# A change to a kernel

A Trainium2 kernel in raw Bass. Each change is traced through the code before it is run; then its result is given, and at the end why.

## The inputs

From the reference program:

~~~python
D_MODEL = 1024
BATCH = 1
SEQ = 1024
DEPTH = 1
DEC_BATCH = 8
DEC_SEQ = 8
PAST_LEN = 512
PAGE_SIZE = 128
DIFF_HEADS = 8
DIFF_HEAD_DIM = 64
DIFF_V_DIM = 2 * DIFF_HEAD_DIM
ROT_DIM = DIFF_HEAD_DIM // 4
ROPE_THETA = 500000.0
Q_BLOCK = 128
RET_HEADS = 4
RET_KEY_DIM = 256
RET_VALUE_DIM = 512
RET_THETA = 10000.0
RET_CHUNK = 128
FFN_HIDDEN = ((8 * D_MODEL // 3 + 255) // 256) * 256
NORM_EPS = 1e-5
NEG_INF = -1e30
DIFF_QK_W = DIFF_HEADS * 2 * DIFF_HEAD_DIM
DIFF_V_W = DIFF_HEADS * DIFF_V_DIM
RET_QK_W = RET_HEADS * RET_KEY_DIM
RET_V_W = RET_HEADS * RET_VALUE_DIM
IN_WIDTHS = (DIFF_QK_W, DIFF_QK_W, DIFF_V_W, RET_QK_W, RET_QK_W, RET_V_W, RET_V_W, D_MODEL, D_MODEL)
IN_W = sum(IN_WIDTHS)
kernel_name = "hybrid_diffattn_retention_decode_step"
F32 = jnp.float32
_drawn_inputs = setup_inputs
def setup_inputs(seed: int = 0) -> dict:
    key = jax.random.key(seed)
    ks = jax.random.split(key, 24)
    n_pages = PAST_LEN // PAGE_SIZE
    n_used = DEC_BATCH * n_pages
    n_phys = n_used + n_used // 4
    page_table = jax.random.permutation(ks[0], n_phys)[:n_used].reshape(DEC_BATCH, n_pages).astype(jnp.int32)
    def nrm(k, shape, scale):
        return scale * jax.random.normal(k, shape, F32)
    return {
        "x_prompt": nrm(ks[1], (BATCH, SEQ, D_MODEL), 1.0),
        "x_sample": nrm(ks[2], (DEC_BATCH, DEC_SEQ, D_MODEL), 1.0),
        "cache_k": nrm(ks[3], (DEPTH, n_phys, PAGE_SIZE, DIFF_HEADS, 2, DIFF_HEAD_DIM), 1.0),
        "cache_v": nrm(ks[4], (DEPTH, n_phys, PAGE_SIZE, DIFF_HEADS, DIFF_V_DIM), 1.0),
        "state_ret": nrm(ks[5], (DEPTH, DEC_BATCH, RET_HEADS, RET_KEY_DIM, RET_VALUE_DIM), 0.5),
        "page_table": page_table,
        "norm_mix_g": 1.0 + nrm(ks[6], (DEPTH, D_MODEL), 0.02),
        "w_in": nrm(ks[7], (DEPTH, D_MODEL, IN_W), D_MODEL ** -0.5),
        "b_gate": nrm(ks[8], (DEPTH, 2 * D_MODEL), 0.02),
        "lambda_q1": nrm(ks[9], (DEPTH, DIFF_HEAD_DIM), 0.1),
        "lambda_k1": nrm(ks[10], (DEPTH, DIFF_HEAD_DIM), 0.1),
        "lambda_q2": nrm(ks[11], (DEPTH, DIFF_HEAD_DIM), 0.1),
        "lambda_k2": nrm(ks[12], (DEPTH, DIFF_HEAD_DIM), 0.1),
        "subln_g": 1.0 + nrm(ks[13], (DEPTH, DIFF_V_DIM), 0.02),
        "w_pa": nrm(ks[14], (DEPTH, DIFF_V_W, D_MODEL), DIFF_V_W ** -0.5),
        "w_pb": nrm(ks[15], (DEPTH, RET_V_W, D_MODEL), RET_V_W ** -0.5),
        "w_o": nrm(ks[16], (DEPTH, D_MODEL, D_MODEL), D_MODEL ** -0.5),
        "norm_ffn_g": 1.0 + nrm(ks[17], (DEPTH, D_MODEL), 0.02),
        "w_gu": nrm(ks[18], (DEPTH, D_MODEL, 2 * FFN_HIDDEN), D_MODEL ** -0.5),
        "w_down": nrm(ks[19], (DEPTH, FFN_HIDDEN, D_MODEL), FFN_HIDDEN ** -0.5),
        "norm_final_g": 1.0 + nrm(ks[20], (D_MODEL,), 0.02),
    }
def setup_inputs(seed=0):
    import zlib
    import numpy as np
    out = dict(_drawn_inputs(seed))
    spreads = {}
    factors = {'b_gate': 8.0,
     'lambda_q1': 8.0,
     'lambda_k1': 8.0,
     'subln_g': 6.538,
     'norm_ffn_g': 4.284,
     'norm_final_g': 2.957}
    for name, (base, spread) in spreads.items():
        noise = np.random.default_rng([zlib.crc32(name.encode()), seed]).standard_normal(out[name].shape)
        drawn = base * np.exp(spread * noise) if base else spread * noise
        out[name] = __import__('jax').numpy.asarray(drawn.astype(out[name].dtype))
    for name, factor in factors.items():
        out[name] = (out[name] * factor).astype(out[name].dtype)
    return out
~~~

## The kernel

This version passes the check below. Parts that the changes do not touch are left out, as marked.

~~~python
import math
from contextlib import ExitStack
import numpy as np
import concourse.bass as bass
from concourse import mybir
F = mybir.dt.float32
R = mybir.dt.float32r
I32 = mybir.dt.int32
BF = mybir.dt.bfloat16
ALU = mybir.AluOpType
ACT = mybir.ActivationFunctionType
AX = mybir.AxisListType
D = 1024
TP = 1024
DB, DS = 8, 8
TS = DB * DS
T = TP + TS
NT = TP // 128 + 1
SAMPLE = NT - 1
KD = D // 128
# ... lines 21 to 23 left out
DH, DHD, DV = 8, 64, 128
# ... lines 25 to 28 left out
NEG = -1e30
EPS = 1e-5
LAM_INIT = 0.8 - 0.6 * math.exp(-0.3 * 0)
WN = 512
N_TM = 14
N_FM = 8
N_GU = FFN // 256
DOWN_K = [8, 8, 6]
CHUNKS = [(0, 384), (384, 384), (768, 320)]
RING = 6
# ... lines 39 to 41 left out
W_TM, W_FM = 0, N_TM
W_PA = W_FM + N_FM
W_PB = W_PA + 2
W_O = W_PB + 4
W_GU = W_O + 2
W_DN = W_GU + N_GU
N_W = W_DN + 2 * len(DOWN_K)
W_NK = [KD] * W_DN + [k for k in DOWN_K for _ in range(2)]
# ... lines 50 to 59 left out
    return sum(len(OPERANDS[plain(m)]) for m in range(n)) + (OPERANDS[plain(n)].index(name) if name else 0)
def v_step(n, name):
    return sum(len(V_STEPS[plain(m)]) for m in range(n)) + V_STEPS[plain(n)].index(name) + 1
# ... lines 63 to 68 stand in the diff
    return TS if t == SAMPLE else 128
def banks_before(w):
    n = 0
    for v in range(w):
        if v == W_GU:
            n += 2 * NT
        n += 0 if W_GU <= v < W_DN else NT if v < W_FM or W_O <= v < W_GU or v >= W_DN else 12
    return n + (2 * NT if w == W_GU else 0)
class Count:
# ... lines 78 to 85 left out
    def value(self):
        return self.n if self.i is None else self.i * self.per + self.n
# ... lines 88 to 92 left out
def hybrid_layer(nc, x_prompt, x_sample, cache_k, cache_v, state_ret, page_table, norm_mix_g, w_in, b_gate,
                 lambda_q1, lambda_k1, lambda_q2, lambda_k2, subln_g, w_pa, w_pb, w_o, norm_ffn_g, w_gu,
                 w_down, norm_final_g, c_ident, c_rope_diff, c_rope_ret, c_causal, c_comb,
# ... lines 96 to 98 left out
    sb = lambda name, shape, dt=F, st=ctx: st.enter_context(nc.sbuf_tensor(name, shape, dt))
# ... lines 100 to 105 left out
    ident = sb("ident", [128, 128])
    gain = sb("gain", [128, T])
    rope_diff = sb("rope_diff", [128, NT, 2, 16])
    stage = [sb(f"stage{h}", [128, KD // 2, WN]) for h in range(2)]
    w_h = [sb(f"w_h{s}", [128, KD, WN], R) for s in range(2)]
    w_l = [sb(f"w_l{s}", [128, KD, WN], R) for s in range(2)]
    edge = sb("edge", [128, 3328])
    bias = sb("bias", [128, 16])
    ss = sb("ss", [128, NT])
    rstd = sb("rstd", [128, NT])
    newton = sb("newton", [128, NT])
    ones = sb("ones", [128, 1])
# ... lines 118 to 136 left out
    xt_h1, xt_l1, xs_hl1, acc1 = activations(1, st)
    st.close()
    st = ExitStack()
    xt_h2, xt_l2, xs_hl2, acc2 = activations(2, st)
    st.close()
    x_rows = acc1[:, :].rearrange("p (t d) -> p t d", d=D)
# ... lines 143 to 145 left out
    stage_loaded = [sem("stage_loaded0"), sem("stage_loaded1")]
    ones_set = sem("ones_set")
# ... lines 148 to 150 left out
    w_high = sem("w_high")
    w_split = sem("w_split")
    bank_full = sem("bank_full")
    mix_full, mix_free = sem("mix_full"), sem("mix_free")
    bank_free = sem("bank_free")
    x_loaded = [sem(f"x_loaded{i}") for i in range(3)]
    const_loaded = sem("const_loaded")
    ident_loaded = sem("ident_loaded")
    gain_loaded = sem("gain_loaded")
    dve_step = sem("dve_step")
    norm_sems = {n: {k: sem(f"{k}_{n}") for k in ("squares", "variance", "deviation", "scaled", "high")
                     if (n, k) != ("final", "high")} for n in ("mix", "ffn", "final")}
# ... lines 163 to 170 left out
    def w_source(w):
        if w < W_PA:
            return w_in[0].rearrange("(k p) n -> p k n", p=128)[:, :, w * WN:(w + 1) * WN]
        if w < W_PB:
            return w_pa[0].rearrange("(k p) n -> p k n", p=128)[:, :, (w - W_PA) * WN:(w - W_PA + 1) * WN]
        if w < W_O:
            half, n = divmod(w - W_PB, 2)
            return w_pb[0].rearrange("(k p) n -> p k n", p=128)[:, half * KD:(half + 1) * KD, n * WN:(n + 1) * WN]
        if w < W_GU:
            return w_o[0].rearrange("(k p) n -> p k n", p=128)[:, :, (w - W_O) * WN:(w - W_O + 1) * WN]
        chunk, n = divmod(w - W_DN, 2)
        k0 = sum(DOWN_K[:chunk])
        return w_down[0].rearrange("(k p) n -> p k n", p=128)[:, k0:k0 + DOWN_K[chunk], n * WN:(n + 1) * WN]
    def load_half(sp, src, h, nk=KD):
        lo, hi = 4 * h, min(4 * h + 4, nk)
        mid = (lo + hi) // 2
        for a, b in ((lo, mid), (mid, hi)):
            sp.dma_start(stage[h][:, a - lo:b - lo, :], src[:, a:b, :]).then_inc(stage_loaded[h], 16)
    def load_w_half(sp, w, h):
# ... lines 190 to 196 stand in the diff
            load_w_half(sp, w, h)
    def load_w_in(sp, i, w):
# ... lines 199 to 209 stand in the diff
        for h in range(2):
            for u in range(2):
                sp.dma_start(stage[h][:, :, 256 * u + 128 * (n % 2):256 * u + 128 * (n % 2) + 128],
                             src[:, 4 * h:4 * h + 4, u * FFN + n * 128:u * FFN + (n + 1) * 128]).then_inc(
                                 stage_loaded[n % 2], 16)
    def gpsimd_program(pool):
        def split(w, s, nk=KD, used=None, beat=None, done=None, no=None, loaded=None):
            if used is not None:
                pool.wait_ge(bank_full, used)
            if done is not None:
                pool.wait_ge(op_done, done)
            no, loaded = (w, w * 32) if no is None else (no, loaded)
            for h in range(2):
                lo, hi = 4 * h, min(4 * h + 4, nk)
                pairs = [(k, k + 1) for k in range(lo, hi)]
                pool.wait_ge(stage_loaded[h], loaded + 32)
                for a, b in pairs:
                    src = stage[h][:, a - lo:b - lo, :]
                    if beat is not None:
                        pool.wait_ge(mix_ready, beat + (8 * h + a - lo) * 13 // 16 + 1)
# ... lines 230 to 236 stand in the diff
                    last = nc.gpsimd.tensor_tensor(w_l[s][:, a:b, :], stage[h][:, a - lo:b - lo, :],
                                                   w_h[s][:, a:b, :].bitcast(F), ALU.subtract)
                last.then_inc(w_split, 1)
# ... lines 240 to 247 stand in the diff
                assert banks_before(v + 1) - banks_before(v - 1) == step or v + 2 >= w0 + 2 * n
                assert banks_before(v - 1) == banks_before(w0 - 1) + (v - w0) // 2 * step
                assert banks_before(v) == banks_before(w0) + (v - w0) // 2 * step
            with pool.Fori(0, n) as i:
                split(i * 2 + w0, w0 % 2, used=i * step + banks_before(w0 - 1))
                split(i * 2 + (w0 + 1), (w0 + 1) % 2, used=i * step + banks_before(w0))
        split_loop(2, 4)
        for w in range(W_VR, W_FM + 2):
            i = w - W_VR - 1
            split(w, w % 2, used=banks_before(w - 1), beat=max(0, 16 * i - 2) if 0 <= i < 4 else None)
        split_loop(16, 4)
        for w in range(W_PB, W_GU):
            split(w, w % 2, used=banks_before(w - 1))
        for n in range(PAIRS):
            for name in OPERANDS[plain(n)]:
                o = operand(n, name)
                pool.wait_ge(op_high, o + 1)
                nc.gpsimd.tensor_tensor(op_l(o), op_source(n, name), op_h(o).bitcast(F), ALU.subtract).then_inc(op_split, 1)
        for w in range(W_DN, N_W):
            first = {W_DN: operand(PAIRS - 1), W_DN + 1: N_OPERANDS}
            split(w, w % 2, W_NK[w], used=None if w in first else banks_before(w - 1), done=first.get(w),
                  no=tile_no(w), loaded=32 * W_GU + 64 * N_GU + 32 * (w - W_DN))
    def act_square(act, tag, src, t):
        p, squares = rows(t), norm_sems[tag]["squares"]
        if t:
            act.wait_ge(squares, t)
        nc.scalar.activation(edge[0:p, 2176:3200], src[0:p, t, :], ACT.Square,
                             accum_out=ss[0:p, t:t + 1]).then_inc(squares, 1)
    def act_deviation(act, tag, t):
        p, s = rows(t), norm_sems[tag]
        act.wait_ge(s["variance"], t + 1)
        nc.scalar.activation(rstd[0:p, t:t + 1], ss[0:p, t:t + 1], ACT.Sqrt).then_inc(s["deviation"], 1)
    def dve_rstd(dve, tag, t):
        p, s = rows(t), norm_sems[tag]
        v, y, z = ss[0:p, t:t + 1], rstd[0:p, t:t + 1], newton[0:p, t:t + 1]
        dve.wait_ge(s["squares"], t + 1)
        nc.vector.tensor_scalar(v, v, 1.0 / D, EPS, ALU.mult, ALU.add).then_inc(s["variance"], 1)
        dve.wait_ge(s["deviation"], t + 1)
        dstep.done(nc.vector.reciprocal(y, y))
        dstep.wait(dve)
        dstep.done(nc.vector.scalar_tensor_tensor(z, y, v, y, ALU.mult, ALU.mult))
        dstep.wait(dve)
        dstep.done(nc.vector.tensor_scalar(z, z, -0.5, 1.5, ALU.mult, ALU.add))
        dstep.wait(dve)
        dstep.done(nc.vector.tensor_tensor(y, y, z, ALU.mult))
        dstep.wait(dve)
# ... lines 294 to 297 left out
    def dve_scale_tile(dve, tag, src, t, place=None):
        p, s = rows(t), norm_sems[tag]
        if place is not None and t >= 2:
            dve.wait_ge(bank_full, place(1) + 1)
        nc.vector.scalar_tensor_tensor(scaled_rows(tag, t), src[0:p, t, :], rstd[0:p, t:t + 1], gain[0:p, 0:D], ALU.mult,
                                       ALU.mult).then_inc(s["scaled"], 1)
    def pe_norm_tile(pe, tag, t, place):
        p, (full, free, bank) = rows(t), norm_banks[tag]
        pe.wait_ge(norm_sems[tag]["scaled"], t + 1)
        for b in range(2):
            g = place(b)
            pe.wait_ge(free, g + 1)
            for k in range(4):
                last = nc.tensor.transpose(psum[:, bank(g), 128 * k:128 * k + p],
                                           scaled_rows(tag, t)[:, (4 * b + k) * 128:(4 * b + k + 1) * 128], ident[0:p, 0:p])
            last.then_inc(full, 1)
    def transposed(tag, g, t):
        return psum[:, norm_banks[tag][2](g), :].rearrange("p (k n) -> p k n", k=4)[:, :, 0:rows(t)]
    def act_high_tile(act, tag, t, place, xh, xs):
        for b in range(2):
            g = place(b)
            act.wait_ge(norm_banks[tag][0], g + 1)
            if t == SAMPLE:
                nc.scalar.copy(xs[:, 4 * b:4 * b + 4, 0:TS], transposed(tag, g, t))
            nc.scalar.copy(xh[:, 4 * b:4 * b + 4, t * 128:t * 128 + rows(t)],
                           transposed(tag, g, t)).then_inc(norm_sems[tag]["high"], 1)
    def dve_low_tile(dve, tag, t, place, xh, xl, xs):
        for b in range(2):
            g = place(b)
            dve.wait_ge(norm_sems[tag]["high"], 2 * t + b + 1)
            ks = slice(4 * b, 4 * b + 4)
            high = xh[:, ks, t * 128:t * 128 + rows(t)].bitcast(F)
            if t == SAMPLE:
# ... lines 331 to 345 stand in the diff
                at = slice(t * 128, t * 128 + 128)
                if t == SAMPLE:
                    passes = ((xs[:, k, :], w_h), (xs[:, k, :], w_l))
                else:
                    passes = ((xh[:, k, at], w_h), (xl[:, k, at], w_h), (xh[:, k, at], w_l))
                for n, (x, w) in enumerate(passes):
                    last = nc.tensor.matmul(psum[:, bank, :], x, w[s][:, k, :], start=k == 0 and n == 0,
                                            stop=k == nk - 1 and n == len(passes) - 1)
            last.then_inc(bank_full, 1)
            if behind is not None:
                behind(t)
    def pe_feature_tile(pe, xh, xl, s, split, g, order=range(4), free=None, ready=None, beside=None):
        for j, m in enumerate(order):
            for c in range(3):
                count, bank = g(3 * j + c)
                if c == 0:
                    pe.wait_ge(bank_free, count + 3)
            for k in range(KD):
                if beside is not None:
                    beside(j, k)
                if j == 0 and k % 4 == 0:
                    pe.wait_ge(w_split, split + k // 4)
                if j == 0 and ready is not None:
                    pe.wait_ge(*ready(k))
                for n, (w, x) in enumerate(((w_h, xh), (w_h, xl), (w_l, xh))):
                    for c, (a, width) in enumerate(CHUNKS):
                        ins = nc.tensor.matmul(psum[:, g(3 * j + c)[1], 0:width], w[s][:, k, m * 128:(m + 1) * 128],
                                               x[:, k, a:a + width], start=k == 0 and n == 0,
                                               stop=k == KD - 1 and n == 2)
                        if k == KD - 1 and n == 2:
                            ins.then_inc(bank_full, 1)
                if free is not None and j == 3 and k < KD - 1:
# ... lines 378 to 402 stand in the diff
            sp.sem_inc(stored[s], 16)
        sp.wait_ge(mix_full, 2 * NT)
# ... lines 405 to 411 stand in the diff
                sp.wait_ge(roped, n_roped)
            if n_raw is not None:
                sp.wait_ge(raw_ready, n_raw)
# ... lines 415 to 437 left out
    G_TM = 0
    def pe_project(pe):
        pe.wait_ge(ident_loaded, 16)
# ... lines 441 to 468 stand in the diff
                t, g = u % NT, G_TM + u
                act.wait_ge(bank_full, i * (2 * NT) + (g + 1))
                act.wait_ge(stored[u % 3], i * (16 * 6) + 16 * (u // 3 + 1))
                slot = edge[0:rows(t), u % 3 * WN:(u % 3 + 1) * WN]
                nc.scalar.copy(slot, psum[0:rows(t), g % RING, :]).then_inc(raw_ready, 1)
                if t == SAMPLE:
                    act.wait_ge(raw_ready, i * (2 * NT) + (u + 1))
                    nc.scalar.copy(edge[0:TS, 2560:3072], psum[TS:2 * TS, g % RING, :]).then_inc(half_ready, 1)
# ... lines 477 to 483 left out
        act_gates(act)
    dstep = Count(dve_step)
# ... lines 486 to 498 stand in the diff
            dve.wait_ge(half_ready, n_half)
            return nc.vector.tensor_tensor(p, p, edge[0:TS, 2560:3072], ALU.add)
        def rotate_diff(u):
            p, t = rows(u % NT), u % NT
            slot = edge[0:p, u % 3 * WN:(u % 3 + 1) * WN].rearrange("p (g d) -> p g d", d=DHD)
# ... lines 504 to 521 left out
                    rotate(u)
                dstep.end(n)
        def copies(first, n):
# ... lines 525 to 531 stand in the diff
        dve_kr_decode(dve)
        dve_vr_attention(dve)
        dve.wait_ge(roped, 8 * NT + 6)
# ... lines 535 to 549 left out
    mix = att_view(TP)
    mix_t = att_view(TP)
    k_t = [att_view(HALF) for _ in range(3)]
    k_t = [k_t[1], k_t[2], k_t[0]]
    q_t = [att_view(HALF) for _ in range(2)]
    v_in = [att_view(HALF).rearrange("p (b d) -> p b d", d=DV) for _ in range(3)]
# ... lines 556 to 564 stand in the diff
    att_const = sem("att_const")
    lam_step = sem("lam_step")
    mask_ready = sem("mask_ready")
# ... lines 568 to 584 left out
    for h in range(DH):
        X_AT[h * NQ], X_AT[h * NQ + 1] = ("K", 2 * h + 1), ("Q", 2 * h + 1)
        if h:
            X_AT[h * NQ + 2] = ("O", 2 * h - 1)
        if h + 1 < DH:
            X_AT[h * NQ + 3], X_AT[h * NQ + 4] = ("Q", 2 * h + 2), ("K", 2 * h + 2)
        X_AT[h * NQ + 6] = ("O", 2 * h)
    X_LAST = ("O", 2 * DH - 1)
    X_ORDER = [("K", 0), ("Q", 0)] + [X_AT[n] for n in range(STEPS) if n in X_AT] + [X_LAST]
    X_LOADS = [x for x in X_ORDER if x[0] != "O"]
# ... lines 595 to 611 left out
    def sp_att_constants(sp):
        sp.dma_start(causal, c_causal).then_inc(att_const, 16)
        for n, v in enumerate((lambda_q1, lambda_q2, lambda_k1, lambda_k2)):
            sp.dma_start(lam_in[:, n, :], v[0].partition_broadcast(128)).then_inc(att_const, 16)
        with nc.allow_non_contiguous_dma(reason="one gain a partition"):
            sp.dma_start(sub_gain[:, :], subln_g[0].rearrange("(p o) -> p o", o=1)).then_inc(att_const, 16)
# ... lines 618 to 686 left out
    def pe_vr_attention(pe):
# ... lines 688 to 751 left out
        pe.wait_ge(mask_ready, 2)
        scores(0)
        project(AHEAD - 7)
        for n in range(STEPS):
            before, behind = groups_in(n)
# ... lines 757 to 766 left out
    def act_vr_attention(act):
# ... lines 768 to 775 left out
        def keys(x):
            act.wait_ge(x_full, x_index(x) + 1)
            nc.scalar.copy(k_t[x[1] % 3], psum[:, XB, :]).then_inc(x_read, 1)
        def out_rows(n):
            qb, half = n % NQ, n // 4
            act.wait_ge(out_full, n + 1)
            if n % 4 == 0 and half >= 2:
                act.wait_ge(x_full, x_index(("O", half - 2)) + 1)
# ... lines 784 to 794 left out
        for n in range(STEPS):
# ... lines 796 to 807 left out
            if n == 1:
                act.wait_ge(s_norm, 3)
                nc.scalar.activation(o_square, o_square, ACT.Sqrt).then_inc(s_norm, 1)
# ... lines 811 to 816 left out
    def act_att_constants(act):
        act.wait_ge(att_const, 96)
        nc.scalar.copy(causal_b, causal).then_inc(mask_ready, 1)
        nc.scalar.copy(ident_b, ident[:, :]).then_inc(mask_ready, 1)
        act.wait_ge(lam_step, 1)
        nc.scalar.activation(lam_exp[:, :], lam_sum[:, :], ACT.Exp).then_inc(lam_step, 1)
    def dve_att_constants(dve):
        dve.wait_ge(att_const, 96)
        dstep.done(nc.vector.tensor_tensor(lam_prod, lam_in[:, 0:2, :], lam_in[:, 2:4, :], ALU.mult))
        dstep.wait(dve)
        nc.vector.tensor_reduce(lam_sum[:, :], lam_prod, AX.X, ALU.add).then_inc(lam_step, 1)
    def dve_lambda(dve):
        dve.wait_ge(lam_step, 2)
# ... lines 830 to 834 left out
    def dve_vr_attention(dve):
# ... lines 836 to 854 left out
        def queries(x):
            dve.wait_ge(x_full, x_index(x) + 1)
            nc.vector.tensor_scalar(q_t[x[1] % 2], psum[:, XB, :], DHD ** -0.5, None, ALU.mult).then_inc(x_read, 1)
# ... lines 858 to 971 left out
    class Beside:
# ... lines 973 to 975 left out
        def to(self, kg):
            while self.at is not None and self.at < kg:
                self.at = next(self.steps, None)
    def pe_token_groups(pe, w0):
        for u in range(VR_UNITS):
            w, t, g = w0 + u // NT, u % NT, NT * w0 + u
            if u >= 2 or w0 != W_KR:
# ... lines 983 to 989 stand in the diff
                else:
                    passes = ((xt_h1[:, k, at], w_h), (xt_l1[:, k, at], w_h), (xt_h1[:, k, at], w_l))
# ... lines 992 to 997 left out
    def act_token_unit(act, w0, u):
# ... lines 999 to 1001 left out
        nc.scalar.copy(edge[0:rows(t), u % 3 * WN:(u % 3 + 1) * WN],
                       psum[0:rows(t), VB + u % 2, :]).then_inc(raw_ready, 1)
        act.wait_ge(raw_ready, g + 1)
        if t == SAMPLE:
            act.wait_ge(roped, 4 * NT + 2 + u // NT * NT if w0 == W_KR else 8 * NT + 2 + u // NT)
            nc.scalar.copy(edge[0:TS, 2560:3072], psum[TS:2 * TS, VB + u % 2, :]).then_inc(half_ready, 1)
            act.wait_ge(half_ready, w0 + u // NT + 1)
        act.sem_inc(bank_free, 1)
    def sp_kr_decode(sp):
# ... lines 1011 to 1038 left out
            load_rope(u)
        for s in range(3):
            sp.wait_ge(stored[s], 16 * (1 + G_KR // 3))
# ... lines 1042 to 1049 stand in the diff
        for s in range(DB):
            at = dec_kg(s)
            if s == 0:
# ... lines 1053 to 1072 left out
    def pe_kr_decode(pe):
# ... lines 1074 to 1134 left out
        pe.wait_ge(bank_free, RING + G_KR)
# ... lines 1136 to 1158 left out
    def act_kr_decode(act):
# ... lines 1160 to 1163 left out
        def page(s, p):
            for e in range(2):
                act.wait_ge(page_full, 8 * s + 2 * p + e + 1)
                act.wait_ge(half_scored, max(8 * s + 2 * p + e - 1, 0))
                nc.scalar.copy(page_t[e], psum[:, PT_ + e, :]).then_inc(page_ready, 1)
        act.wait_ge(new_full, 1)
        nc.scalar.copy(k_new_t, psum[:, 0, :].rearrange("p (h t) -> p h t", h=DH)).then_inc(new_t_ready[0], 1)
        beside = Beside(unit_steps())
        for s in range(DB):
# ... lines 1173 to 1185 left out
            nc.scalar.copy(s_mix_t[0:DS, NPG, :], psum[0:DS, BM, NPG * TS:(NPG + 1) * TS]).then_inc(s_mix_ready, 1)
# ... lines 1187 to 1189 left out
            nc.scalar.copy(o_rows, psum[:, BQ, 0:256]).then_inc(s_rows_ready, 1)
# ... lines 1191 to 1541 left out
    def pe_gates(pe):
        def sample_piece(row, x):
# ... lines 1544 to 1583 left out
            if (m, x) == (7, 4):
                pe.wait_ge(nn_ready, i + 1)
                pe.wait_ge(ns_ready, 2 * DB * (i + 1))
                for v in range(VT):
                    last = nc.tensor.transpose(psum[:, BN, v * 128:(v + 1) * 128], nr_rows[:, v * 128:(v + 1) * 128],
                                               ident[:, :])
                last.then_inc(nrr_full, 1)
        def last_row():
            row = ROWS - 1
            w, m, s = W_FM + row // 4, row % 4, row // 4 % 2
            for k in range(KD):
                for c, (a, width) in enumerate(CHUNKS):
# ... lines 1596 to 1598 left out
                    elif k == 0:
                        pe.wait_ge(bank_free, RING + G_FM + gate_holder(q) + 1)
                    sample_piece(row, 3 * k + c)
                    for n, (wt, x) in enumerate(((w_h, xt_h1), (w_h, xt_l1), (w_l, xt_h1))):
# ... lines 1603 to 1609 left out
        def gate_groups():
            for q in range(3 * ROWS - 3):
# ... lines 1612 to 1616 left out
                    pe.wait_ge(x_read, len(X_ORDER))
                else:
                    pe.wait_ge(bank_free, RING + G_FM + q - 1)
# ... lines 1620 to 1626 stand in the diff
                    if k == KD - 1:
                        last.then_inc(bank_full, 1)
                    yield
# ... lines 1630 to 1634 left out
        def transposes(c):
            pe.wait_ge(rc_loaded, 32 * (c + 1))
            pe.wait_ge(pt_ready, c)
            for x, a in ((rq_in, 0), (rk_in, KT)):
                for k in range(KT):
                    last = nc.tensor.transpose(psum[:, BT, (a + k) * 128:(a + k + 1) * 128], x[:, k * 128:(k + 1) * 128],
                                               ident[:, :])
# ... lines 1642 to 1697 left out
    def act_gates(act):
        def sample_piece(row, x):
            g, r = divmod(row, 4)
            i, m = divmod(row, 8)
            if (m, x) == (0, 14):
                act.wait_ge(nt_full, i + 1)
                nc.scalar.copy(nqk_t, psum[:, BN, 0:2 * KT * TS].rearrange("p (k n) -> p k n", n=TS)).then_inc(nt_read, 1)
# ... lines 1705 to 1709 left out
            if (m, x) == (1, 9):
                act.wait_ge(nr_full, 2 * i + 1)
                act.wait_ge(nrr_full, i)
                nc.scalar.copy(nr_rows, psum[:, BA, :]).then_inc(nr_read, 1)
# ... lines 1714 to 1716 left out
        def unit(q):
# ... lines 1718 to 1731 left out
            else:
# ... lines 1733 to 1739 left out
                if c == 2:
                    act.wait_ge(bank_free, RING + G_FM + q + 1)
# ... lines 1742 to 1756 left out
        def chunk_t(c):
            act.wait_ge(rt_full, c + 1)
            act.wait_ge(ro_full, c)
            nc.scalar.copy(qk_t, psum[:, BT, :].rearrange("p (k n) -> p k n", n=128)).then_inc(rt_read, 1)
# ... lines 1761 to 1984 left out
    G_M, G_O, G_O1 = banks_before(W_PA), banks_before(W_O), banks_before(W_O) + NT
# ... lines 1986 to 1991 left out
    def o1_place(*what):
        return G_O1 + O1_ORDER.index(what)
# ... lines 1994 to 2012 left out
    def act_refill(act, q, k):
# ... lines 2014 to 2018 left out
        if q < N_MERGE:
            act.wait_ge(xin_loaded[n % 3], 16 * (n // 3 + 1))
            nc.scalar.copy(xt_h2[:, k, :], refill_source(q, n)).then_inc(xh_ready, 1)
        else:
            act.wait_ge(merged, (N_MERGE - 1) * UNITS + k + 1)
            nc.scalar.copy(xs_hl2[:, k, 0:TS], m_t[:, k, TP:T])
            nc.scalar.copy(xt_h2[:, k, 0:TP], m_t[:, k, 0:TP]).then_inc(xh_ready, 1)
    def dve_refill(dve, q, k):
        n = q * KD + k
        dve.wait_ge(xh_ready, n + 1)
        if q < N_MERGE:
            nc.vector.tensor_tensor(xt_l2[:, k, :], refill_source(q, n), xt_h2[:, k, :].bitcast(F),
                                    ALU.subtract).then_inc(xt_ready, 1)
        else:
            nc.vector.tensor_tensor(xs_hl2[:, k, TS:2 * TS], m_t[:, k, TP:T], xs_hl2[:, k, 0:TS].bitcast(F), ALU.subtract)
            nc.vector.tensor_tensor(xt_l2[:, k, 0:TP], m_t[:, k, 0:TP], xt_h2[:, k, 0:TP].bitcast(F),
                                    ALU.subtract).then_inc(xt_ready, 1)
    def sp_finish(sp):
# ... lines 2037 to 2057 left out
        for t in range(NT):
            sp.dma_start(h_rows[0:rows(t), t, :], token_rows(x_prompt, x_sample, t)).then_inc(x_loaded[x_group(t)], 16)
# ... lines 2060 to 2078 left out
        for t in range(NT):
            sp.dma_start(h_rows[0:rows(t), t, :], h_keep[t * 128:t * 128 + rows(t), :]).then_inc(x_loaded[x_group(t)], 16)
        def load_h(c, t):
            n, nk, k0 = c * NT + t, DOWN_K[c], sum(DOWN_K[:c])
            if n >= 2:
                sp.wait_ge(xt_ready, (N_MERGE + 1) * KD + n - 1)
            sp.dma_start(edge[:, XIN[n % 2]:XIN[n % 2] + nk * rows(t)].rearrange("p (k n) -> p k n", k=nk),
                         h_t[k0 * 128:(k0 + nk) * 128, t * 128:t * 128 + rows(t)].rearrange(
# ... lines 2087 to 2099 left out
        for c in range(1, len(DOWN_K)):
# ... lines 2101 to 2104 left out
            if c + 1 < len(DOWN_K):
# ... lines 2106 to 2109 left out
        for s in range(2):
            sp.wait_ge(a_stored[s], 16 * DH)
        sp.wait_ge(copied, 16 * 4 * NT)
# ... lines 2113 to 2128 stand in the diff
        pe.wait_ge(bank_free, RING + G_GU)
        def plain_pair(n):
            for block, names in enumerate((("A11", "A12"), ("A21", "A22"))):
                if n:
                    pe.wait_ge(v_done, v_step(n - 1, "g" if block == 0 and plain(n - 1) else "h" if plain(n - 1) else "c12"))
                for k in range(KD):
# ... lines 2135 to 2137 left out
                    for i, (w, x) in enumerate(((op_h, xt_h2), (op_h, xt_l2), (op_l, xt_h2))):
# ... lines 2139 to 2143 left out
        def product(n, name, x):
            o, no = operand(n, name), fast_no(n, name)
            if no >= 4:
                m, j = divmod(no - 4, 7)
                pe.wait_ge(v_done, v_step(FRONT + m, READ_BY[OPERANDS[False][j]]))
            elif no < 3:
                pe.wait_ge(v_done, v_step(FRONT - 1, "g" if no == 0 else "h"))
            pe.wait_ge(op_split, o + 1)
            for c in range(2):
                at = slice(HC * c, HC * (c + 1))
                for k in range(4):
                    for i, (w, low) in enumerate(((op_h, False), (op_h, True), (op_l, False))):
                        last = nc.tensor.matmul(psum[:, 2 * (no % 4) + c, 0:HC], w(o)[:, k, :], x_piece(x, k, low)[:, at],
# ... lines 2157 to 2174 left out
        def last_pair_read(t):
            if t == 3:
                pe.wait_ge(v_done, v_step(PAIRS - 1, "h"))
# ... lines 2178 to 2184 stand in the diff
        act.wait_ge(bank_full, g + 1)
        nc.scalar.copy(edge[0:TS, 2560:3072], psum[TS:2 * TS, g % RING, :]).then_inc(half_ready, 1)
        act.wait_ge(half_ready, n)
    def act_finish(act):
# ... lines 2189 to 2191 left out
        act_half(act, G_O + SAMPLE, N_TM + 1)
        def high_operand(q):
            made = op_after(q)
            if made is None:
# ... lines 2196 to 2200 left out
            if name[0] == "A":
                act.wait_ge(stage_loaded[n % 2], stage_loads(n))
            else:
                act.wait_ge(sums_ready, 2 * (n - FRONT) + (2 if name == "S4" else 1))
            nc.scalar.copy(op_h(o), op_source(n, name)).then_inc(op_high, 1)
        def high_sums(k):
            act.wait_ge(t_step, 3 * k + 1)
            for t in range(1, 5):
                last = nc.scalar.copy(t_piece(t, k, False), t_sum(t, k))
            last.then_inc(t_step, 1)
        for t in range(NT + 2):
            if t == SAMPLE:
                act.wait_ge(norm_sems["ffn"]["squares"], t)
                act_half(act, o1_place("O", t), N_TM + 2)
            if 1 <= t <= NT:
                act_deviation(act, "ffn", t - 1)
            if t < NT:
                act.wait_ge(bank_free, RING + o1_place("O", t) + 1)
# ... lines 2219 to 2221 left out
            if 1 <= t <= SLOTS:
                if t == 1:
                    act.wait_ge(bank_full, G_O + NT)
# ... lines 2225 to 2232 left out
        def first_product(n):
            act.wait_ge(op_done, operand(n, "A11") + 1)
            act.wait_ge(v_done, v_step(n - 1, "h" if plain(n - 1) else "g2"))
            nc.scalar.copy(halves(part_a), both(n, "A11")).then_inc(s_done, 1)
# ... lines 2237 to 2257 left out
        def high(c, t):
            n, nk = c * NT + t, DOWN_K[c]
# ... lines 2260 to 2265 left out
            nc.scalar.copy(dst, edge[:, XIN[n % 2]:XIN[n % 2] + nk * rows(t)].rearrange("p (k n) -> p k n", k=nk)).then_inc(
# ... lines 2267 to 2269 left out
        for w in range(W_DN, N_W):
# ... lines 2271 to 2275 left out
            if w == N_W - 1:
                for t in range(NT - 1):
                    act.wait_ge(bank_free, RING + g + t + 1)
# ... lines 2279 to 2286 left out
        act.wait_ge(bank_free, RING + banks_before(N_W))
        act_square(act, "final", h_rows, SAMPLE)
        act_deviation(act, "final", SAMPLE)
    def dve_finish(dve):
        dve.wait_ge(state_stored, 16 * RH)
        for q in range(N_MERGE):
            for f in range(UNITS):
# ... lines 2294 to 2304 left out
                dve.wait_ge(bank_free, RING + G_M + 3 * (n + 1))
# ... lines 2306 to 2311 left out
        def add_rows(t, n, g, half):
# ... lines 2313 to 2318 left out
            nc.vector.tensor_tensor(h, h, psum[0:rows(t), g % RING, :], ALU.add).then_inc(bank_free, 1)
        for t in range(NT):
            dve.wait_ge(x_loaded[x_group(t)], 2 * X_GROUPS[x_group(t)] * 16)
            add_rows(t, 0, G_O + t, N_TM + 1)
        dve.wait_ge(gain_loaded, 32)
# ... lines 2324 to 2331 left out
        def sum_t(k):
            if k == 0:
                dve.wait_ge(copied, 16 * 3 * NT)
                dve.wait_ge(bank_full, banks_before(W_GU))
# ... lines 2336 to 2346 left out
            nc.vector.tensor_tensor(t_sum(4, k), t_sum(2, k), t_sum(4, k), ALU.subtract).then_inc(t_step, 1)
# ... lines 2348 to 2352 left out
        def sum_weights(n):
            dve.wait_ge(stage_loaded[n % 2], stage_loads(n))
# ... lines 2355 to 2361 left out
            nc.vector.tensor_tensor(a21, a11, a21, ALU.subtract).then_inc(sums_ready, 1)
        def last_sum(n):
# ... lines 2364 to 2366 left out
            nc.vector.tensor_tensor(a12, a12, s2_sum, ALU.subtract).then_inc(sums_ready, 1)
# ... lines 2368 to 2381 left out
        def fast_steps(n, name):
# ... lines 2383 to 2403 left out
            if name == "A22":
                dve.wait_ge(op_done, operand(n, "A22") + 1)
                dve.wait_ge(v_done, v_step(n, "c22"))
                nc.vector.tensor_tensor(halves(a), halves(a), both(n, "A22"), ALU.subtract).then_inc(v_done, 1)
# ... lines 2408 to 2430 left out
        def low(c, t):
            n, nk = c * NT + t, DOWN_K[c]
# ... lines 2433 to 2438 left out
            nc.vector.tensor_tensor(dst, src, high.bitcast(F), ALU.subtract).then_inc(xt_ready, 1)
        for t in range(3):
            low(0, t)
        for w in range(W_DN, N_W):
            c, n = divmod(w - W_DN, 2)
            for t in range(NT):
                if c == 0 and n == 0 and t + 3 < NT:
                    low(0, t + 3)
                if w == W_DN:
                    dve.wait_ge(x_loaded[x_group(t)], 3 * X_GROUPS[x_group(t)] * 16)
# ... lines 2449 to 2451 left out
                if w == N_W - 1:
                    if t == 0:
                        dve.wait_ge(gain_loaded, 48)
# ... lines 2455 to 2482 left out
def tables():
# ... lines 2484 to 2499 left out
    causal = np.where(i[:, None] >= i[None, :], 0.0, NEG).astype(f)
# ... lines 2501 to 2544 left out
~~~

## The check

Each version is built for the chip and then run in the instruction-level simulator with its race detector on. The run must end, and the outputs must be finite and agree with the reference within bounds. A version can fail by a data race, a semaphore race, a deadlock, NaN or inf, wrong values, a read of memory that it has not written, or a refusal by the build. The simulator fills memory that was never written with NaN and refuses most reads of bytes that still belong to an earlier tile. The race detector takes semaphore waits and drains, with what follows from them, as order. Queue order serves between TensorE's matmuls and transposes, except in the row-tile case below; on another engine it does not order a compute instruction's write after an earlier compute instruction's read, whatever the distance. It also counts as data races, when nothing orders them, two engines on one PSUM bank and 32-partition quadrant, reads included; two matmuls from different row tiles of one tiling mode into one bank and quadrant; and two Pool instructions in which different Q7 cores both read or both write the same 16 partitions, the cores being counted from each operand's start partition. A wait on an engine's compute instruction covers its earlier compute instructions. Most reads of SBUF or PSUM bytes last written under another tensor's name are refused, padding included.

## Change 1, to the kernel above

~~~diff
--- before.py
+++ after.py
@@ -63,6 +63,9 @@
 def s_step(n, name):
     return sum(len(S_STEPS[plain(m)]) for m in range(n)) + S_STEPS[plain(n)].index(name) + 1
 N_OPERANDS = operand(PAIRS)
+PIECES = 2 * KD - 4
+def split_count(w, h):
+    return KD * w + 4 * (h + 1) if w < 2 else PIECES + 2 * w + h + 1
 def tile_no(w):
     return w - N_GU if w >= W_DN else w
 def rows(t):
@@ -190,7 +193,7 @@
         if w == W_DN:
             sp.wait_ge(op_split, N_OPERANDS)
         elif w >= 1:
-            sp.wait_ge(w_split, 2 * (tile_no(w) - 1) + h + 1)
+            sp.wait_ge(w_split, split_count(tile_no(w) - 1, h))
         load_half(sp, w_source(w), h, W_NK[w])
     def load_w(sp, w):
         for h in range(2):
@@ -199,11 +202,11 @@
         col = i * (2 * WN) + w * WN
         src = w_in[0].rearrange("(k p) n -> p k n", p=128)[:, :, bass.ds(col, WN)]
         for h in range(2):
-            sp.wait_ge(w_split, i * 4 + (2 * (w - 1) + h + 1))
+            sp.wait_ge(w_split, i * 4 + (PIECES + 2 * (w - 1) + h + 1))
             load_half(sp, src, h)
     def load_pair(sp, n):
         if n < 2:
-            sp.wait_ge(w_split, 2 * W_GU)
+            sp.wait_ge(w_split, PIECES + 2 * W_GU)
         else:
             sp.wait_ge(op_split, operand(n - 1))
         src = w_gu[0].rearrange("(k p) n -> p k n", p=128)
@@ -230,7 +233,7 @@
                     last = nc.gpsimd.tensor_tensor(w_h[s][:, a:b, :], src, one.unsqueeze(1).to_broadcast([128, b - a, WN]),
                                                    ALU.mult)
                 last.then_inc(w_high, 1)
-                pool.wait_ge(w_high, no * 2 + (h + 1))
+                pool.wait_ge(w_high, no * 2 + (PIECES + h + 1))
                 for a, b in pairs:
                     if beat is not None:
                         pool.wait_ge(mix_ready, beat + (8 * h + 4 + a - lo) * 13 // 16 + 1)
@@ -240,8 +243,14 @@
         nc.gpsimd.memset(ones[:, :], 1.0).then_inc(ones_set, 1)
         nc.gpsimd.memset(exponent[:, :], -0.5).then_inc(ones_set, 1)
         pool.wait_ge(ones_set, 2)
-        split(0, 0)
-        split(1, 1)
+        def first_low(w):
+            for k in range(KD):
+                pool.wait_ge(w_high, KD * w + k + 1)
+                nc.gpsimd.tensor_tensor(w_l[w][:, k, :], stage[k // 4][:, k % 4, :], w_h[w][:, k, :].bitcast(F),
+                                        ALU.subtract).then_inc(w_split, 1)
+        first_low(0)
+        pool.wait_ge(mix_free, 2 + 2 * (NT - 1))
+        first_low(1)
         def split_loop(w0, n):
             step = banks_before(w0 + 1) - banks_before(w0 - 1)
             for v in range(w0, w0 + 2 * n, 2):
@@ -331,15 +340,18 @@
                 nc.vector.tensor_tensor(xs[:, ks, TS:2 * TS], transposed(tag, g, t), high, ALU.subtract)
             nc.vector.tensor_tensor(xl[:, ks, t * 128:t * 128 + rows(t)], transposed(tag, g, t), high,
                                     ALU.subtract).then_inc(norm_banks[tag][1], 1)
-    def pe_token_tile(pe, xh, xl, xs, s, split, g, nk=KD, ready=None, ahead=None, behind=None):
+    def pe_token_tile(pe, xh, xl, xs, s, split, g, nk=KD, ready=None, ahead=None, behind=None, pieces=False,
+                      inside=None):
         for t in range(NT):
             if ahead is not None:
                 ahead(t)
             count, bank = g(t)
             pe.wait_ge(bank_free, count + 1)
             for k in range(nk):
-                if t == 0 and k % 4 == 0:
-                    pe.wait_ge(w_split, split + k // 4)
+                if inside is not None and (t, k) in inside:
+                    pe_norm_tile(pe, "mix", inside[t, k], lambda b: 2 * inside[t, k] + b)
+                if t == 0 and (pieces or k % 4 == 0):
+                    pe.wait_ge(w_split, split + (k if pieces else k // 4))
                 state = ready(t, k) if ready is not None else None
                 if state is not None:
                     pe.wait_ge(*state)
@@ -378,25 +390,25 @@
                     ins.then_inc(free, 1)
     def sp_load_gain(sp, g):
         sp.dma_start(gain[:, 0:D], g.partition_broadcast(128)).then_inc(gain_loaded, 16)
-    X_GROUPS = [1, 3, NT - 4]
+    X_GROUPS = [1, 1, NT - 2]
     def x_group(t):
-        return 0 if t == 0 else 1 if t < 4 else 2
+        return min(t, 2)
     def token_rows(x, xs, t):
         return x[0, t * 128:(t + 1) * 128, :] if t < SAMPLE else xs.rearrange("b t d -> (b t) d")
     def sp_project(sp):
         def load_x(t):
             sp.dma_start(x_rows[0:rows(t), t, :], token_rows(x_prompt, x_sample, t)).then_inc(x_loaded[x_group(t)], 16)
         load_x(0)
+        load_half(sp, w_source(0), 0)
+        sp.dma_start(ident[:, :], c_ident).then_inc(ident_loaded, 16)
         sp_load_gain(sp, norm_mix_g[0])
-        sp.dma_start(ident[:, :], c_ident).then_inc(ident_loaded, 16)
-        load_half(sp, w_source(0), 0)
-        for t in range(1, 4):
-            load_x(t)
+        load_x(1)
         load_half(sp, w_source(0), 1)
-        for t in range(4, NT):
+        for t in range(2, NT):
             load_x(t)
         load_w(sp, 1)
         sp.dma_start(rope_diff[:, :, :, :], c_rope_diff).then_inc(const_loaded, 16)
+        sp_att_constants(sp)
         with nc.allow_non_contiguous_dma(reason="16 biases a partition"):
             sp.dma_start(bias[:, :], b_gate[0].rearrange("(m p) -> p m", p=128)).then_inc(const_loaded, 16)
         for s in range(3):
@@ -405,7 +417,6 @@
         sp.wait_ge(const_loaded, 32)
         sp.dma_start(pages, page_table.rearrange("(o b) n -> o (b n)", o=1)).then_inc(const_loaded, 16)
         sp.wait_ge(const_loaded, 48)
-        sp_att_constants(sp)
         def store(i, j, t, n_roped, n_raw):
             u = NT * j + t
             if n_roped is not None:
@@ -441,28 +452,45 @@
         pe_norm_tile(pe, "mix", 0, lambda b: b)
         def token_tiles(i, **more):
             for j in range(2):
-                pe_token_tile(pe, xt_h1, xt_l1, xs_hl1, j, i * 4 + (2 * j + 1),
-                              lambda t: (i * (2 * NT) + (G_TM + NT * j + t), (G_TM + NT * j + t) % RING),
-                              **(more if j == 0 else {}))
-        ahead_of = {0: [1], 1: [2, 3], 2: [4], 3: [5, 6], 4: [7], 5: [8]}
-        def ahead(t):
-            for u in ahead_of.get(t, []):
-                pe_norm_tile(pe, "mix", u, lambda b: 2 * u + b)
-        token_tiles(0, ahead=ahead, ready=lambda t, k: (mix_free, 2 + 2 * (t + 1)) if k == 0 else None)
+                pe_token_tile(pe, xt_h1, xt_l1, xs_hl1, j, i * 4 + (PIECES + 2 * j + 1),
+                              lambda t: (i * (2 * NT) + (G_TM + NT * j + t), (G_TM + NT * j + t) % RING))
+        inside = {(0, 7): 1, (1, 4): 2, (2, 2): 3, (2, 7): 4, (3, 4): 5, (4, 1): 6, (4, 6): 7, (5, 4): 8}
+        for j in range(2):
+            pe_token_tile(pe, xt_h1, xt_l1, xs_hl1, j, KD * j + 1, lambda t: (G_TM + NT * j + t, (G_TM + NT * j + t) % RING),
+                          ready=None if j else lambda t, k: (mix_free, 2 + 2 * t + k // 4 + 1) if k % 4 == 0 else None,
+                          pieces=True, inside=None if j else inside)
         with pe.Fori(1, W_KR // 2) as i:
             token_tiles(i)
         pe_kr_decode(pe)
         pe_vr_attention(pe)
         pe_gates(pe)
     def act_project(act):
-        for t in range(NT + 2):
-            if 1 <= t <= NT:
-                act_deviation(act, "mix", t - 1)
-            if t < NT:
-                act.wait_ge(x_loaded[x_group(t)], X_GROUPS[x_group(t)] * 16)
-                act_square(act, "mix", x_rows, t)
-            if t >= 2:
-                act_high_tile(act, "mix", t - 2, lambda b: 2 * (t - 2) + b, xt_h1, xs_hl1)
+        def first_high(w, ks):
+            for k in ks:
+                act.wait_ge(stage_loaded[k // 4], 32 * (w + 1))
+                nc.scalar.copy(w_h[w][:, k, :], stage[k // 4][:, k % 4, :]).then_inc(w_high, 1)
+        def square(t):
+            act.wait_ge(x_loaded[x_group(t)], X_GROUPS[x_group(t)] * 16)
+            act_square(act, "mix", x_rows, t)
+        def high_tile(t):
+            act_high_tile(act, "mix", t, lambda b: 2 * t + b, xt_h1, xs_hl1)
+        act.wait_ge(ones_set, 2)
+        nc.scalar.activation(rstd[:, 0:1], ones[:, :], ACT.Sqrt)
+        square(0)
+        act_deviation(act, "mix", 0)
+        first_high(0, range(4))
+        high_tile(0)
+        square(1)
+        first_high(0, [4])
+        act_deviation(act, "mix", 1)
+        first_high(0, [5, 6, 7])
+        for t in range(2, NT):
+            square(t)
+            act_deviation(act, "mix", t)
+            high_tile(t - 1)
+            if 4 <= t < 8:
+                first_high(1, [2 * (t - 4), 2 * (t - 4) + 1])
+        high_tile(NT - 1)
         act_att_constants(act)
         with act.Fori(0, W_KR // 2) as i:
             for u in range(2 * NT):
@@ -486,13 +514,19 @@
     def dve_project(dve):
         dve.sem_inc(bank_free, RING)
         dve.sem_inc(mix_free, 2)
-        dve.wait_ge(gain_loaded, 16)
-        for t in range(NT + 1):
-            if t < NT:
-                dve_rstd(dve, "mix", t)
-                dve_scale_tile(dve, "mix", x_rows, t)
-            if t:
-                dve_low_tile(dve, "mix", t - 1, lambda b: 2 * (t - 1) + b, xt_h1, xt_l1, xs_hl1)
+        def low_tile(t):
+            dve_low_tile(dve, "mix", t, lambda b: 2 * t + b, xt_h1, xt_l1, xs_hl1)
+        for t in range(NT):
+            if t == 1:
+                low_tile(0)
+            dve_rstd(dve, "mix", t)
+            if t == 0:
+                dve.wait_ge(gain_loaded, 16)
+            if t > 1:
+                low_tile(t - 1)
+            dve_scale_tile(dve, "mix", x_rows, t)
+        dve_att_constants(dve)
+        low_tile(NT - 1)
         dve.wait_ge(const_loaded, 32)
         def combine(i, u, n_half):
             p = edge[0:TS, u % 3 * WN:(u % 3 + 1) * WN]
@@ -525,7 +559,6 @@
             with dve.Fori(first, first + n) as i:
                 for j in range(2):
                     combine(i, NT * j + SAMPLE, i * 2 + (j + 1)).then_inc(roped, 1)
-        dve_att_constants(dve)
         rotations(0, 2, rotate_diff, 0)
         copies(2, 1)
         dve_lambda(dve)
@@ -556,9 +589,9 @@
     qk_in = [att_view(HALF).rearrange("p (b d) -> p b d", d=128) for _ in range(2)]
     o_half = [edge[:, 1536 + HALF * s:1536 + HALF * (s + 1)].rearrange("p (b d) -> p b d", d=DV) for s in range(2)]
     a_out = [gain[:, HALF * s:HALF * (s + 1)] for s in range(2)]
-    causal = gain[:, 0:128]
-    lam_in = gain[:, 128:384].rearrange("p (n d) -> p n d", d=DHD)
-    lam_prod = gain[:, 384:512].rearrange("p (n d) -> p n d", d=DHD)
+    causal = edge[:, 1664:1792]
+    lam_in = edge[:, 1792:2048].rearrange("p (n d) -> p n d", d=DHD)
+    lam_prod = edge[:, 3200:3328].rearrange("p (n d) -> p n d", d=DHD)
     causal_b = edge[:, 3072:3136].bitcast(BF)
     ident_b = edge[:, 3136:3200].bitcast(BF)
     o_squared = edge[:, 3200:3328]
@@ -983,7 +1016,7 @@
                 pe.wait_ge(bank_free, RING + g - 1)
             for k in range(KD):
                 if t == 0 and k % 4 == 0:
-                    pe.wait_ge(w_split, 2 * w + k // 4 + 1)
+                    pe.wait_ge(w_split, split_count(w, k // 4))
                 at, s = slice(t * 128, t * 128 + 128), w % 2
                 if t == SAMPLE:
                     passes = ((xs_hl1[:, k, :], w_h), (xs_hl1[:, k, :], w_l))
@@ -1042,8 +1075,6 @@
         for x, col in ((q_new, QA), (k_new, KA)):
             sp.dma_start(x, proj[TP:T, col:col + D]).then_inc(new_loaded, 16)
         sp.dma_start(comb, c_comb).then_inc(new_loaded, 16)
-        sp.wait_ge(mask_ready, 2)
-        sp.wait_ge(lam_step, 2)
         load_own(0)
         beside = Beside(unit_steps())
         numbers = page_numbers(0)
@@ -1620,7 +1651,7 @@
                 for k in range(KD):
                     sample_piece(row, 8 * c + k)
                     if m == 0 and c == 0 and k % 4 == 0:
-                        pe.wait_ge(w_split, 2 * w + k // 4 + 1)
+                        pe.wait_ge(w_split, split_count(w, k // 4))
                     for n, (wt, x) in enumerate(((w_h, xt_h1), (w_h, xt_l1), (w_l, xt_h1))):
                         last = nc.tensor.matmul(psum[:, BG + q % 2, 0:width], wt[s][:, k, m * 128:(m + 1) * 128],
                                                 x[:, k, a:a + width], start=k == 0 and n == 0, stop=k == KD - 1 and n == 2)
@@ -2113,16 +2144,16 @@
     def pe_finish(pe):
         with pe.Fori(0, N_MERGE) as i:
             for j in range(2):
-                pe_feature_tile(pe, xt_h2, xt_l2, j, i * 4 + (2 * (W_PA + j) + 1),
+                pe_feature_tile(pe, xt_h2, xt_l2, j, i * 4 + split_count(W_PA + j, 0),
                                 lambda c: (i * 24 + (G_M + 12 * j + c), (G_M + 12 * j + c) % RING),
                                 free=xt_free if j else None,
                                 ready=None if j else lambda k: (xt_ready, i * KD + (k + 1)))
-        pe_token_tile(pe, xt_h2, xt_l2, xs_hl2, 0, 2 * W_O + 1, lambda t: (G_O + t, (G_O + t) % RING),
+        pe_token_tile(pe, xt_h2, xt_l2, xs_hl2, 0, split_count(W_O, 0), lambda t: (G_O + t, (G_O + t) % RING),
                       ready=lambda t, k: (xt_ready, N_MERGE * KD + k + 1) if t == 0 else None)
         def behind(t):
             if t >= 2:
                 pe_norm_tile(pe, "ffn", t - 2, lambda b: o1_place("N", t - 2, b))
-        pe_token_tile(pe, xt_h2, xt_l2, xs_hl2, 1, 2 * (W_O + 1) + 1, lambda t: (o1_place("O", t), o1_place("O", t) % RING),
+        pe_token_tile(pe, xt_h2, xt_l2, xs_hl2, 1, split_count(W_O + 1, 0), lambda t: (o1_place("O", t), o1_place("O", t) % RING),
                       behind=behind)
         behind(NT)
         behind(NT + 1)
@@ -2178,7 +2209,7 @@
         for w in range(W_DN, N_W):
             c, n = divmod(w - W_DN, 2)
             g = banks_before(w)
-            pe_token_tile(pe, xt_h2, xt_l2, xs_hl2, w % 2, 2 * tile_no(w) + 1, lambda t: (g + t, (g + t) % RING), DOWN_K[c],
+            pe_token_tile(pe, xt_h2, xt_l2, xs_hl2, w % 2, split_count(tile_no(w), 0), lambda t: (g + t, (g + t) % RING), DOWN_K[c],
                           ahead=last_pair_read if w == W_DN else None,
                           ready=lambda t, k: (xt_ready, (N_MERGE + 1) * KD + c * NT + t + 1) if k == 0 and n == 0 else None)
     def act_half(act, g, n):
~~~

### Trace

1. Inventory, in diff order.
- `PIECES` and `split_count` give new values for `w_split`.
- SP waits in `load_w_half`, `load_w_in` and `load_pair` move by that offset.
- Pool's wait on `w_high` moves by `PIECES`.
- Pool's `split(0,0)` and `split(1,1)` become `first_low`, with one wait on `mix_free`.
- `pe_token_tile` gains `pieces` and `inside`.
- `X_GROUPS` becomes [1,1,7]. The SP load order changes, and `sp_att_constants` moves earlier.
- PE's first two token tiles are unrolled, with norm tiles inside the k loops of the first.
- ACT is rewritten: a warm-up Sqrt into `rstd`, and `first_high` writing `w_h`.
- DVE is reordered, and `dve_att_constants` moves ahead of `low_tile(8)`.
- `causal`, `lam_in` and `lam_prod` move from `gain` to `edge`.
- Two SP waits in `sp_kr_decode` go. The remaining PE waits use `split_count`.

2. Counts of `w_split`. `KD`=8 and `PIECES`=12. Tile 0 gives 1..8 and tile 1 gives 9..16, one per k; from tile 2 on there is one per half. Tile 2 gives 17 and 18, and `split_count(2,0)`=12+4+1=17. In PE's Fori at i=1, j=0 the wait is 4+12+1=17; at j=1 it is 19, tile 3's first half. `load_pair` waits for 12+2*W_GU, and the total is 16+2*(W_GU-2), the same number. `load_w_in` for w=2, h=0 waits 15, more than the 12 that frees stage 0; h=1 waits 16. `load_w_half` for w=1 waits 4 and 8. The feature loop's `i * 4 + split_count(W_PA + j, 0)` advances by two tiles a trip. All agree.

3. Counts of `w_high`. ACT makes 16 increments. Pool's split of tile 2 waits 4+12+1=17 after its own increment. Could Pool's increments mix with ACT's? `first_low(1)` ends on `w_high` >= 16, before any Pool increment, so the two sources are ordered. At `W_DN`, `tile_no` gives W_GU and 2*W_GU+13, which continues the count.

4. Stage and weight buffers. ACT waits `stage_loaded[k // 4]` >= 32*(w+1), and each half adds 32. Pool reads the same stage bytes only after the matching `w_high`, which carries ACT's wait. SP overwrites stage 0 after `w_split` 4, which lies behind both readers. Pool's tile 2 rewrites `w_h[0]` and `w_l[0]` after `bank_full` 9; PE reached that past `w_split` 8, so Pool's own earlier reads are covered. Tile 3 has 18 and 16 in those places. The copy from fp32 to float32r and the bitcast subtract suit SBUF operands of ACT and Pool.

5. Warm-up: does `activation(rstd[:, 0:1], ones...)` collide with `act_deviation(0)`, both on ACT? The square that follows raises `squares`; DVE waits for it and raises `variance`; ACT waits `variance` before the second write. A wait on an engine's compute instruction covers its earlier compute instructions, so the write is ordered. `ones` is written before `ones_set` 2, which ACT awaits. DVE's first access to `rstd` follows `deviation`.

6. First trips for deadlock. PE's norm 0 needs `scaled` 1, hence `gain_loaded`, `square(0)` and deviation 0; none needs PE. ACT then makes k 0..3 and does `high_tile(0)`. DVE does `low_tile(0)`, taking `mix_free` to 4. PE's t=0 waits 3 at k=0 and 4 at k=4. At (0,7) norm 1 needs `scaled` 2: ACT's `square(1)`, piece 4 and deviation 1 do not wait on PE. Pieces 5..7 then let `w_split` reach 8.

7. Middle trip. At (2,7) norm 4 has g=8,9 and needs `mix_free` 9 and 10, that is `low_tile(3)`. DVE's t=4 runs `rstd`, `low_tile(3)`, `scale(4)`. `low_tile(3)` needs ACT's `high_tile(3)` and PE's norm 3 at (2,2), which is earlier. ACT at t=4 runs square, deviation, `high_tile(3)`, then pieces 0 and 1 of tile 1; these need stage 0 loaded anew, which hangs only on `w_split` 4. At t=6 stage 1 needs `w_split` 8, already independent of this loop.

8. Last trip. Norm 8 stands at (5,4) and needs `mix_free` 17 and 18, from `low_tile(7)`, fed by norm 7 at (4,6). PE's t=6 is the first to need `bank_free` 7, which must come from the projection loops after ACT's `high_tile(8)`. Norm 8 is already issued at t=5, so no cycle forms. Pool's `first_low(1)` needs `mix_free` 2+16=18; PE's j=0 needs only `w_split` 8, so this closes too. ACT's constants wait `lam_step` 1, which DVE raises before `low_tile(8)`; the loads hang on `w_split` 8 and not on `mix_full`.

9. Partial reads of x. For k%4==0 PE waits 2+2t+k//4+1. `dve_low_tile` raises `mix_free` once per half, after `xl`, and it waited for ACT's high half. At t=8 both `xs` writes precede that increment. j=1 needs no `ready`, since j=0 saw every value.

10. Transposes between matmuls of an open group: does a start flag clear the group? The Trainium skill's PSUM page limits clearing to the bank and the quadrants written. The count `mix_free` with two initial credits implies two banks apart from the ring of six; the line defining them is left out. Reuse of either still waits for DVE's read.

11. Reordered scale. `scale(t)` now follows `low_tile(t-1)`, hence follows PE's read of tile t-1, stronger than before. Gain is awaited before the first scale.

12. Moved constants. Columns 1664:2048 avoid the raw slots 0:1536, the square scratch 2176:3200 and the half rows 2560:3072. `lam_prod` at 3200:3328 meets `o_squared`, used much later. The early DMA could meet `scaled_rows` if the mix rows lie in `edge`; that definition is left out, as is `sub_gain`'s. No printed line puts them there. The total 96 is six DMAs of 16, and both readers await it. DVE's product waits through `dstep` before the reduce.

13. Removed SP waits. Before `load_own(0)` SP has waited on `stored`, whose stores follow `raw_ready` and `roped`. ACT's mask and exp instructions precede its `raw_ready` increments, and DVE's constants precede `roped`. Both reads are therefore covered. The old gain bytes no longer hold them.

14. `X_GROUPS`. Groups hold tiles 0, 1, and 2..8, so 16, 16 and 112; `2 * X_GROUPS[...] * 16` and the threefold form scale with it.

15. Weighing. Counts, first trips and last trips agree, and no printed line shows a fault. The riskiest access is the early DMA into `edge[:, 1664:2048]`: its later readers close through `att_const` 96, but its freedom from earlier users rests partly on the unprinted `scaled_rows`. The forecast is a pass.

Verdict before the run: it passes the check (chance of passing: 79 in 100).

### Result

The version passed the check. It also gave the right result on a Trainium2 chip.

## Why change 1 passed

A near version failed with a semaphore race:

~~~text
SemaphoreRace: Activation (I-18859) waits for semaphore $100 stage_loaded0 >= 16, which can be met by SP (I-973) (incremented it to 16) and also by SP (I-974) (incremented it to 32): on hardware the wait may pass after either.
~~~

From that version to this one:

~~~diff
--- before.py
+++ after.py
@@ -400,7 +400,7 @@
             sp.dma_start(x_rows[0:rows(t), t, :], token_rows(x_prompt, x_sample, t)).then_inc(x_loaded[x_group(t)], 16)
         load_x(0)
+        load_half(sp, w_source(0), 0)
+        sp.dma_start(ident[:, :], c_ident).then_inc(ident_loaded, 16)
         sp_load_gain(sp, norm_mix_g[0])
-        sp.dma_start(ident[:, :], c_ident).then_inc(ident_loaded, 16)
-        load_half(sp, w_source(0), 0)
         load_x(1)
         load_half(sp, w_source(0), 1)
@@ -468,5 +468,5 @@
         def first_high(w, ks):
             for k in ks:
-                act.wait_ge(stage_loaded[k // 4], 32 * w + (16 if w == 0 and k % 4 < 2 else 32))
+                act.wait_ge(stage_loaded[k // 4], 32 * (w + 1))
                 nc.scalar.copy(w_h[w][:, k, :], stage[k // 4][:, k % 4, :]).then_inc(w_high, 1)
         def square(t):
~~~

The easiest place to break is the handover of `stage` to ACT, which now makes the high parts of the first two tiles piece by piece while SP's loads are in flight. `load_half` starts two DMAs per half, and both do `.then_inc(stage_loaded[h], 16)` with no wait between them.

The near version tried to begin after the first quarter, with `32 * w + (16 if w == 0 and k % 4 < 2 else 32)`. Its message says that `stage_loaded0 >= 16` can be met by I-973 or by I-974. These raise it to 16 and to 32, so they are its first two increments: the two DMAs of tile 0's first half. ACT could then copy pieces 0 and 1 before their bytes landed.

This version waits for `32 * (w + 1)`: 32 for tile 0 and 64 for tile 1. That is everything SP has started on the half, because `load_w_half` holds tile 1's load until `w_split` 4 or 8, and `load_w_in` holds tile 2's until 15 or 16. Both values mean every increment has arrived. The moved lines on SP's side do not alter that.

The rule comes from the message, and the Trainium skill's DMA page agrees: when two DMAs in flight share a semaphore, increments of the later one can fill the count for the earlier one.

Pool reads the same `stage` bytes only after the matching `w_high`, so it inherits ACT's wait.

The trace in hindsight. The forecast was right. Step 4 decided it: ACT waits for 32*(w+1), "and each half adds 32". It recounts to 32 and 64, though the step never says why a wait of 16 would be unsafe. Step 10 leans on the left-out `norm_banks`. Step 12 leans on the left-out `scaled_rows` and `sub_gain`. The passing run settles both doubts for the simulator: no race or bank conflict was reported there. Steps 6 to 8 are borne out by a run that ended.

To carry over. When a consumer starts on part of a load made of several DMAs on one semaphore, check that its wait counts every increment except those ordered after the wait or after the increments it counts; a partial count over DMAs with no such order names no particular DMA.
